# A change to a kernel

A Trainium2 kernel in raw Bass. Each change is traced through the code before it is run; then its result is given, and at the end why.

## The inputs

From the reference program:

~~~python
D_MODEL = 1024
BATCH = 1
SEQ = 512
DEPTH = 1
H_A = 8
DQK_A = D_MODEL // 16
DV_A = D_MODEL // 8
QK_A = H_A * DQK_A
V_A = H_A * DV_A
CHUNK = 64
CONV_K = 4
H_B = 8
HD_B = D_MODEL // 8
W_B = H_B * HD_B
QBLK = 128
D_FF = 4 * D_MODEL
EPS = 1e-6
IN_SIZES = (QK_A, QK_A, V_A, V_A, H_A, H_A, W_B, W_B, W_B, D_MODEL, D_MODEL)
IN_COLS = sum(IN_SIZES)
N_MIXERS = 2
RMS_EPS = 1e-6
GN_EPS = 1e-6
NEG_INF = -1e30
NSA_HEADS = 16
NSA_HEAD_DIM = 64
NSA_KV_GROUPS = 4
NSA_Q_PER_GROUP = NSA_HEADS // NSA_KV_GROUPS
NSA_WIDTH = NSA_HEADS * NSA_HEAD_DIM
NSA_KV_WIDTH = NSA_KV_GROUPS * NSA_HEAD_DIM
CMP_BLOCK = 32
CMP_STRIDE = 16
CMP_HIDDEN = 256
SLC_BLOCK = 64
SLC_TOPN = 16
SLC_Q_BLOCK = 32
WIN_SIZE = 512
WIN_Q_BLOCK = 128
FORCED_SCORE = 1e3
NSA_PROJ = NSA_WIDTH + 6 * NSA_KV_WIDTH + 3 * NSA_HEADS + 3 * NSA_WIDTH
REL_BUCKETS = 32
REL_MAX_DIST = 128
RET_HEADS = 4
RET_QK_DIM = 256
RET_V_DIM = 512
RET_QK_WIDTH = RET_HEADS * RET_QK_DIM
RET_CHUNK = 128
def setup_inputs(seed=0):
    out = dict(first_inputs(seed))
    for name, value in second_inputs(seed + 1).items():
        if name != "x":
            out[name + "_2"] = value
    return out
def setup_inputs(seed=0):
    import zlib
    import numpy as np
    out = dict(_drawn_inputs(seed))
    spreads = {}
    factors = {'b_gate': 8.0, 'sb_q_norm_g': 3.121, 'sb_k_norm_g': 2.911, 'nsa_cmp_k_pos_2': 2.681}
    for name, (base, spread) in spreads.items():
        noise = np.random.default_rng([zlib.crc32(name.encode()), seed]).standard_normal(out[name].shape)
        drawn = base * np.exp(spread * noise) if base else spread * noise
        out[name] = __import__('jax').numpy.asarray(drawn.astype(out[name].dtype))
    for name, factor in factors.items():
        out[name] = (out[name] * factor).astype(out[name].dtype)
    return out
~~~

## The kernel

This version passes the check below. Parts that the changes do not touch are left out, as marked.

~~~python
from contextlib import ExitStack
import numpy as np
import concourse.bass as bass
from concourse import mybir
ALU = mybir.AluOpType
ACT = mybir.ActivationFunctionType
AX_X = mybir.AxisListType.X
F32 = mybir.dt.float32
F32R = mybir.dt.float32r
P = 128
S = 512
D = 1024
TB = S // P
KT = D // P
SLAB = 256
EPS = 1e-6
HA = 8
DQK = 64
HB = 8
HD = 128
DFF = 4 * D
HN = 16
DH = 64
GN = 4
NCMP = 31
CSTRIDE = 16
CLEN = 32
BUCKETS = 32
NEG = -1e30
QA, KA, VA, OA, IF = 0, 512, 1024, 2048, 3072
QB, KB, VB, GA, GB = 3088, 4112, 5136, 6160, 7184
NQ, NKC, NVC, NKS, NVS, NKW, NVW, NG, NZ = 0, 1024, 1280, 1536, 1792, 2048, 2304, 2560, 2608
CAUSAL_AT = (0, 512, 1024, 896)
CAUSAL_W = (512, 384, 256, 128)
CAUSAL = 1280
ROWS_AT = (896, 1024, 512, 0)
ROWS_W = (128, 256, 384, 512)
V_MIX, V_MLP, V_PRE, V_MNORM, V_CONV, V_BGATE, V_POSK, V_POSV, V_QN, V_KN, V_ROWS = (
    0, 8, 16, 24, 32, 64, 80, 96, 112, 113, 114)
C_ID, C_TRI, C_NEG, C_MIN, C_STRIP, C_VALID, C_ALL = 0, 128, 256, 384, 512, 592, 596
REV = S + P
OH_REV, OH_W = 1024, 1024 + REV
# ... lines 43 to 49 stand in the diff
    c = np.zeros((P, C_ALL), np.float32)
    c[:, C_ID:C_ID + P] = j == s
# ... lines 52 to 68 left out
        self.eng, self.sem, self.n, self.shift = eng, sem, 0, 0
    def link(self, ins):
        ins.then_inc(self.sem, 1)
        self.n += 1
        self.eng.wait_ge(self.sem, self.n + self.shift)
def program(nc, a, out):
    with ExitStack() as ctx:
        def sem(name):
            return ctx.enter_context(nc.semaphore(name))
        base = -(-nc.sbuf_base // 64) * 64
        top = [base]
        def sb(name, shape, dt=F32, at=None):
            size = int(np.prod(shape[1:])) * 4
            if at is None:
                at = top[0]
                top[0] += -(-size // 32) * 32
                assert top[0] <= nc.sbuf_usable_end, (name, top[0])
            return nc.alloc_sbuf_tensor_at(name, shape, dt, offset=at)
        x_sb = sb("x_sb", [P, TB, D])
        act_hi = sb("act_hi", [P, KT, S], F32R)
        act_lo = sb("act_lo", [P, KT, S], F32R)
        w_raw = [sb(f"w_raw{i}", [P, KT, SLAB]) for i in range(2)]
        w_hi = [sb(f"w_hi{i}", [P, KT, SLAB], F32R) for i in range(2)]
        w_lo = [sb(f"w_lo{i}", [P, KT, SLAB], F32R) for i in range(2)]
# ... lines 93 to 99 stand in the diff
        q_b = sb("q_b", [P, HB, S], at=arena + 3 * K16)
        k_b = sb("k_b", [P, HB, S], at=arena + 4 * K16)
        v_b = sb("v_b", [P, TB, D], at=arena + K16)
# ... lines 103 to 113 left out
        later0 = sb("later0", [P, 256], at=t1 + 6144)
        attn_b = sb("attn_b", [P, CAUSAL], at=t1 + 7680)
# ... lines 116 to 122 stand in the diff
        kw = sb("kw", [P, 2, S], at=arena + K16 + 4096)
        vs = sb("vs", [P, TB, 256], at=arena + K16 + 8192)
        vw = sb("vw", [P, TB, 256], at=arena + K16 + 12288)
        o_a = sb("o_a", [P, TB, D], at=arena + 2 * K16)
# ... lines 127 to 139 left out
        y2 = sb("y2", [P, TB, D], at=arena)
        gain_bc = sb("gain_bc", [P, D], at=arena + K16)
        xo = sb("xo", [P, TB, D], at=arena + 3 * K16)
        cst = sb("cst", [P, C_ALL])
        vec_rows = sb("vec_rows", [V_ROWS, P])
        vec = sb("vec", [P, V_ROWS])
        bif = sb("bif", [32 + HA, 1])
        ones_row = sb("ones_row", [HA, S], at=arena + 3 * K16)
# ... lines 148 to 153 stand in the diff
        gates_n = sb("gates_n", [P, TB, 48])
        gate_f = sb("gate_f", [48, S], at=tile_t_at)
        table = sb("table", [BUCKETS + 1, HN])
# ... lines 157 to 159 left out
        onehot = sb("onehot", [BUCKETS + 1, OH_W], at=t1 + 4096)
        bias_rev_sb = sb("bias_rev_sb", [HN, 640], at=t1 + 4096 + 4 * OH_W)
        bias_fwd_sb = sb("bias_fwd_sb", [P, 8, HN], at=t1 + 4096 + 4 * OH_W + 2560)
# ... lines 163 to 173 left out
        ps_g = ctx.enter_context(nc.psum_tensor("ps_g", [P, 2, 512], F32))
        ps_z = ctx.enter_context(nc.psum_tensor("ps_z", [P, 1536], F32))
        ps_t = ctx.enter_context(nc.psum_tensor("ps_t", [P, 1536], F32))
        ident = cst[:, C_ID:C_ID + P]
        def col(v, k):
            return vec[:, v + k:v + k + 1]
        def row_picker(i, rows_):
            at = C_STRIP + 39 - i
            return cst[:, at:at + rows_]
# ... lines 183 to 190 stand in the diff
        tile_ready = sem("tile_ready")
        tile_free = [sem(f"tile_free{i}") for i in range(2)]
        ev_act = sem("ev_act")
# ... lines 194 to 198 left out
        vec_ready = sem("vec_ready")
        ones_ready = sem("ones_ready")
# ... lines 201 to 207 stand in the diff
        gate_dve = sem("gate_dve")
        u_ready = sem("u_ready")
# ... lines 210 to 239 left out
        nsa_in = sem("nsa_in")
        oh_mm = sem("oh_mm")
        oh_cp = sem("oh_cp")
# ... lines 243 to 266 left out
        s_pv = sem("s_pv")
        s_out = sem("s_out")
        gain_in = sem("gain_in")
        out_ready = sem("out_ready")
        out_done = sem("out_done")
        W, NW = a["w_in"], a["nsa_w_in"]
        slabs = []
        def add(kind, mat, col0, n, row0=0, w=SLAB):
# ... lines 275 to 278 left out
        N_QA = add("conv", W, QA, 4)
# ... lines 280 to 286 left out
        N_WO = add("wo", a["w_out"], 0, 4)
        N_MLP = len(slabs)
# ... lines 289 to 291 left out
        N_NQ = add("nq", NW, NQ, 4)
# ... lines 293 to 299 left out
        N_NZ = add("nz", NW, NZ, 12)
        N_NO = add("no", a["nsa_w_out"], 0, 4)
        N_ALL = len(slabs)
# ... lines 303 to 309 stand in the diff
        def tiles_of(n):
            return slabs[n][3] // P if slabs[n][4] in FEATURE else TB
# ... lines 312 to 318 stand in the diff
        act_count, dve_count = [0], [0]
        for kind in kinds:
            act_count.append(act_count[-1] + BY_ACT.get(kind, 0))
# ... lines 322 to 324 left out
        def end_tile(n):
            return tile_of[n] + tiles_of(n)
        def wait_tile_free(eng, t, r=0):
            eng.wait_ge(tile_free[t % 2], t // 2 + 1 + MLP_TILES // 2 * r)
        def split_hi(act, n, r=0):
# ... lines 330 to 334 left out
            if n >= 2:
                act.wait_ge(tile_ready, tile_of[n - 1] + MLP_TILES * r)
            nc.scalar.activation(w_hi[b][:, :, 0:w], w_raw[b][:, :, 0:w], ACT.Copy).then_inc(hi_done, 1)
        def split_lo(dve, n, r=0):
            if n >= N_ALL:
                return
            b, w = n % 2, slabs[n][3]
# ... lines 342 to 354 stand in the diff
                    o = ps_g[:, t % 2, :]
                    three = ((w_hi[b][:, k, m], hi[:, k, :]), (w_hi[b][:, k, m], lo[:, k, :]),
                             (w_lo[b][:, k, m], hi[:, k, :]))
                else:
                    o = ps_g[:, t % 2, 0:w]
                    three = ((hi[:, k, m], w_hi[b][:, k, 0:w]), (hi[:, k, m], w_lo[b][:, k, 0:w]),
                             (lo[:, k, m], w_hi[b][:, k, 0:w]))
                for j, (stationary, moving) in enumerate(three):
                    mm = nc.tensor.matmul(o, stationary, moving, start=(k == 0 and j == 0),
# ... lines 364 to 381 stand in the diff
            eng.wait_ge(ev_act, act_count[t] + k + ACT_ROUND * r)
        def after_dve(eng, t, k, r=0):
            eng.wait_ge(ev_dve, dve_count[t] + k + DVE_ROUND * r)
# ... lines 385 to 407 stand in the diff
            g, free = t % 2, tile_free[t % 2]
            f = 2 * s + i
            cols = slice(s * SLAB, (s + 1) * SLAB)
            if kind == "conv":
# ... lines 412 to 418 stand in the diff
                dst = v_a if kind == "va" else v_b
                nc.scalar.copy(dst[:, i, cols], ps_g[:, g, 0:SLAB]).then_inc(free, 1)
            elif kind == "qb":
                dst = q_b[:, f, :] if f < HB else k_b[:, f - HB, :]
                nc.scalar.copy(dst, ps_g[:, g, :]).then_inc(free, 1)
            elif kind in ("oa", "ga"):
                bias = 0.0 if kind == "oa" else half_bg[:, f:f + 1]
                nc.scalar.activation(ev_t[:, g, :], ps_g[:, g, :], ACT.Tanh, bias=bias,
                                     scale=0.5).then_inc(ev_act, 1)
            elif kind == "gb":
                nc.scalar.activation(ev_t[:, g, :], ps_g[:, g, :], ACT.Sigmoid,
                                     bias=col(V_BGATE, 8 + f)).then_inc(ev_act, 1)
                after_dve(act, t, 1)
                nc.scalar.copy(y_hi[:, f, :], ev_t[:, g, :]).then_inc(ev_act, 1)
# ... lines 433 to 436 left out
            elif kind == "nq":
# ... lines 438 to 441 left out
                ins.then_inc(free, 1)
            elif kind in ("nkc", "nvc"):
                pair = pairk if kind == "nkc" else pairv
                for e in range(2):
                    src = ps_g[64 * e:64 * e + 64, g, :]
                    nc.scalar.copy(pair[0:64, 2 * i + e, :], src)
                    ins = nc.scalar.copy(pair[64:128, 2 * i + e, 0:S - 1], src[:, 1:S])
                ins.then_inc(free, 1)
            elif kind in ("nks", "nkw"):
                dst = ks if kind == "nks" else kw
                nc.scalar.copy(dst[:, i, :], ps_g[:, g, :]).then_inc(free, 1)
            elif kind in ("nvs", "nvw"):
                dst = vs if kind == "nvs" else vw
# ... lines 455 to 460 stand in the diff
        def dve_evacuate(dve, order, n, i, r=0):
            kind, s = slabs[n][4], slabs[n][5]
            t = tile_of[n] + i
            g, free = t % 2, tile_free[t % 2]
            f = 2 * s + i
            cols = slice(s * SLAB, (s + 1) * SLAB)
            ps = ps_g[:, g, :]
# ... lines 468 to 496 left out
            elif kind == "up":
# ... lines 498 to 501 left out
                nc.vector.tensor_tensor(up_lo[:, f, :], relu_t[:, g, :], up_hi[:, f, :].bitcast(F32),
                                        ALU.subtract).then_inc(free, 1)
            elif kind in ("wo", "down"):
                tile_done(dve, t, r)
                nc.vector.tensor_tensor(x_sb[:, i, cols], x_sb[:, i, cols], ps[:, 0:SLAB], ALU.add)\
                    .then_inc(free, 1)
            elif kind == "nz":
# ... lines 509 to 512 left out
                if branch == 0:
                    nc.vector.tensor_tensor(o_a[:, i, c], o_a[:, i, c], e, ALU.mult).then_inc(free, 1)
                else:
                    o = o_b if branch == 1 else o_c
# ... lines 517 to 541 stand in the diff
            def load_slab(n):
                mat, row0, col0, w, _, _ = slabs[n]
                if n >= 2:
                    sp.wait_ge(lo_done, n - 1)
                parts = ((0, 0, 32), (32, HA, w - 32)) if n == N_IF else ((0, 0, w),)
                for at, skip, m in parts:
# ... lines 548 to 557 stand in the diff
            up_cols = a["w_up"].rearrange("(k p) n -> p k n", p=P)
            with sp.Fori(0, 4) as r:
                for j in range(MLP_SLABS):
                    n = N_MLP + j
                    sp.wait_ge(lo_done, MLP_SLABS * r + (n - 1))
                    if j < 4:
                        src = up_cols[:, :, bass.ds(r * D + j * SLAB, SLAB)]
                    else:
                        src = down_rows[:, bass.ds(r, 1), :, (j - 4) * SLAB:(j - 3) * SLAB]
                        src = src.rearrange("p q k n -> p (q k) n")
                    sp.dma_start(w_raw[n % 2][:], src).then_inc(raw_landed[n % 2], 16)
            for n in range(N_NQ, N_ALL):
                if n == N_KC:
                    wait_tile_free(sp, tile_of[N_NQ] - 1)
                    for dst, name in ((w1k, "nsa_cmp_k_w1"), (w1v, "nsa_cmp_v_w1")):
                        sp.dma_start(dst[:], a[name].rearrange("(k p) n -> p k n", p=P))\
                            .then_inc(w1_in, 16)
                    for dst, name in ((w2k, "nsa_cmp_k_w2"), (w2v, "nsa_cmp_v_w2")):
                        sp.dma_start(dst[:], a[name].rearrange("(k p) n -> p k n", p=P))\
                            .then_inc(w1_in, 16)
                load_slab(n)
            sp.wait_ge(s_pv, 32)
            sp.dma_start(gain_bc[:], a["post_gain"].partition_broadcast(P)).then_inc(gain_in, 16)
            out_rows = out.rearrange("(b p) n -> p b n", p=P)
            for b in range(TB):
                sp.wait_ge(out_ready, b + 1)
                sp.dma_start(out_rows[:, b, :], xo[:, b, :]).then_inc(out_done, 16)
            sp.wait_ge(out_done, 16 * TB)
# ... lines 586 to 606 stand in the diff
            mm_slab(pe, N_VA + 2)
            pe.wait_ge(u_ready, 1)
            pe.wait_ge(oh_cp, 2)
            for b in range(TB):
                mm = nc.tensor.transpose(ps_t[:, 1024 + b * HA:1024 + (b + 1) * HA],
                                         rows[3][:, b * P:(b + 1) * P], ident[0:HA, 0:HA])
            mm.then_inc(u_t, 1)
            mm_slab(pe, N_VA + 3)
            for h in range(HA):
                n, half, ft = N_QB + h, 64 * (h % 2), h // 2
                if h == 0:
# ... lines 618 to 620 left out
                    wait_tile_free(pe, end_tile(N_QA + 3) - 2)
# ... lines 622 to 688 left out
            for h in range(HB):
# ... lines 690 to 705 left out
                for b in range(TB):
# ... lines 707 to 713 left out
                    if b < 2:
                        mm = nc.tensor.matmul(ps_z[:, at + 2 * P:at + w], cst[:, C_NEG:C_NEG + P],
                                              (later0, later1)[b][:], start=False, stop=True,
                                              skip_group_check=True)
                mm.then_inc(b_sfx, 1)
                mm_tile(pe, n, 1, ks=range(SB_CUT, KT))
            sb_values(HB - 1)
            for n in range(N_GB, N_GB + 4):
# ... lines 722 to 740 stand in the diff
                    pe.wait_ge(w1_in, 64)
# ... lines 742 to 745 left out
                for m in range(2):
                    for k in range(16):
                        mm = nc.tensor.matmul(ps_t[:, m * 512:m * 512 + GN * NCMP],
                                              w1[:, k, m * P:(m + 1) * P], cmp_in[which][:, k, :],
                                              start=(k == 0), stop=(k == 15))
                mm.then_inc(hid_mm, 1)
            compress(0, w1k)
            wait_tile_free(pe, tile_of[N_NG])
# ... lines 754 to 838 left out
            for u in range(32):
# ... lines 840 to 854 left out
                mm.then_inc(s_t, 1)
# ... lines 856 to 860 left out
                for b in range(TB):
                    for s in range(b + 1):
                        at = (b * (b + 1) // 2 + s) * P
                        mm = nc.tensor.matmul(ps_t[:, CAUSAL + b * DH:CAUSAL + (b + 1) * DH],
                                              probs_t[:, at:at + P], values[:, s, g * DH:(g + 1) * DH],
                                              start=(s == 0), stop=(s == b))
# ... lines 867 to 893 stand in the diff
                    act_evacuate(act, n, i)
                if n == N_VA:
                    wait_tile_free(act, tile_of[N_IF])
# ... lines 897 to 899 left out
                if n == N_VA + 2:
                    act.wait_ge(gate_dve, 1)
                    nc.scalar.activation(rows[1][:], rows[1][:], ACT.Exp, scale=-1.0).then_inc(gate_act, 1)
# ... lines 903 to 966 left out
            for n in range(N_GB, N_MLP):
# ... lines 968 to 987 stand in the diff
                    act.wait_ge(kvc_mm, 1)
                for m in range(2):
                    ins = nc.scalar.activation(hid[:, m, :], ps_t[:, m * 512:m * 512 + GN * NCMP],
                                               ACT.Silu)
                ins.then_inc(hid_ready, 1)
# ... lines 993 to 999 stand in the diff
            hidden(0)
            act_evacuate(act, N_KW, 0)
# ... lines 1002 to 1024 left out
            def exps(u):
# ... lines 1026 to 1030 left out
                ins.then_inc(s_probs, 1)
            exps(0)
            for u in range(32):
# ... lines 1034 to 1036 left out
                if u:
                    act.wait_ge(s_pv, u)
                nc.scalar.copy(probs_t[:, 0:512], ps_t[:, 0:512]).then_inc(s_ta, 1)
# ... lines 1040 to 1042 left out
            for n in range(N_NZ + 8, N_NO):
                split_hi(act, n + 1)
# ... lines 1045 to 1054 stand in the diff
            order.link(nc.vector.memset(ones_row[:], 1.0))
            dve.wait_ge(vec_t, 1)
            nc.vector.tensor_copy(vec[:], ps_t[:, 0:V_ROWS]).then_inc(vec_ready, 1)
            dve.wait_ge(vec_ready, 1)
# ... lines 1059 to 1076 stand in the diff
                    order.link(nc.vector.tensor_scalar(rows[1][:], rows[2][:], 0.0, None, ALU.min))
                    order.link(nc.vector.tensor_tensor(rows[1][:], rows[1][:], rows[0][:], ALU.subtract))
# ... lines 1079 to 1086 left out
                    nc.vector.tensor_scalar(rows[0][:], rows[0][:], -1.0, None, ALU.mult).then_inc(gate_dve, 1)
                if n == N_VA + 2:
                    dve.wait_ge(u_t, 1)
                    nc.vector.tensor_copy(u_col[:], ps_t[:, 1024:1024 + TB * HA]
                                          .rearrange("p (b h) -> p b h", h=HA)).then_inc(u_col_ready, 1)
# ... lines 1092 to 1129 left out
            for h in range(HB):
# ... lines 1131 to 1135 left out
                if h == 0:
                    dve.wait_ge(a_y, HA)
                dve_evacuate(dve, order, n, 0)
                dve.wait_ge(b_sfx, h + 1)
                for b in range(TB):
                    zd = ps_z[:, CAUSAL_AT[b]:CAUSAL_AT[b] + P]
                    ins = nc.vector.tensor_tensor(zd, zd, cst[:, C_MIN:C_MIN + P], ALU.min)
                ins.then_inc(b_min, 1)
                dve_evacuate(dve, order, n, 1)
            dve.wait_ge(b_out, HB)
            for n in range(N_GB, N_MLP):
# ... lines 1147 to 1163 stand in the diff
            nc.vector.tensor_scalar(gates_n[:], ps_t[:, 1024:1024 + TB * 48]
                                    .rearrange("p (b c) -> p b c", c=48), 1.0, 0.25, ALU.add,
                                    ALU.mult).then_inc(gates_ready, 1)
# ... lines 1167 to 1232 left out
            for u in range(32):
# ... lines 1234 to 1247 left out
                dve.wait_ge(s_pv, u + 1)
                o = o_b if branch == 1 else o_c
                nc.vector.tensor_tensor(o[:, :, h * DH:(h + 1) * DH],
                                        ps_t[:, CAUSAL:CAUSAL + TB * DH].rearrange("p (b d) -> p b d", d=DH),
                                        rgate[:].unsqueeze(2).broadcast_to([P, TB, DH]),
                                        ALU.mult).then_inc(s_out, 1)
            dve.wait_ge(s_out, 32)
            for n in range(N_NZ + 8, N_NO):
                split_lo(dve, n + 1)
# ... lines 1257 to 1273 stand in the diff
            def mask_diagonals(t, keep):
                for b in range(TB):
                    d = t[:, CAUSAL_AT[b]:CAUSAL_AT[b] + P]
# ... lines 1277 to 1282 stand in the diff
            pool.dma_start(a["bias_fwd"].rearrange("(c p) h -> p c h", p=P), bias_fwd_sb[:])\
                .then_inc(bias_out, 16)
# ... lines 1285 to 1330 left out
    post_gain=("post_norm_gain_2", (D,)),
# ... lines 1332 to 1341 left out
    table = np.asarray(inputs["rel_bias_table_2"])
# ... lines 1343 to 1355 left out
~~~

## The check

Each version is built for the chip and then run in the instruction-level simulator with its race detector on. The run must end, and the outputs must be finite and agree with the reference within bounds. A version can fail by a data race, a semaphore race, a deadlock, NaN or inf, wrong values, a read of memory that it has not written, or a refusal by the build. The simulator fills memory that was never written with NaN and refuses most reads of bytes that still belong to an earlier tile. The race detector takes semaphore waits and drains, with what follows from them, as order. Queue order serves between TensorE's matmuls and transposes, except in the row-tile case below; on another engine it does not order a compute instruction's write after an earlier compute instruction's read, whatever the distance. It also counts as data races, when nothing orders them, two engines on one PSUM bank and 32-partition quadrant, reads included; two matmuls from different row tiles of one tiling mode into one bank and quadrant; and two Pool instructions in which different Q7 cores both read or both write the same 16 partitions, the cores being counted from each operand's start partition. A wait on an engine's compute instruction covers its earlier compute instructions. Most reads of SBUF or PSUM bytes last written under another tensor's name are refused, padding included.

## Change 1, to the kernel above

~~~diff
--- before.py
+++ after.py
@@ -43,7 +43,7 @@
 VEC_PARTS = (("mix_g", (V_MIX, 8)), ("mlp_g", (V_MLP, 8)), ("pre_g", (V_PRE, 8)),
              ("mnorm_g", (V_MNORM, 8)), ("conv_w", (V_CONV, 32)), ("b_gate", (V_BGATE, 16)),
              ("pos_k", (V_POSK, 16)), ("pos_v", (V_POSV, 16)), ("qn_g", (V_QN, 1)), ("kn_g", (V_KN, 1)))
-N_VEC = len(VEC_PARTS) + 2
+ACT_VECS = 5
 def constants():
     j = np.arange(P)[:, None]
     s = np.arange(P)[None, :]
@@ -93,7 +93,9 @@
         arena = top[0]
         K16 = 16384
         top[0] += 6 * K16
-        xn = sb("xn", [P, TB, D], at=arena + 4 * K16)
+        diag = sb("diag", [P, TB, P], at=arena + 2 * K16)
+        squares = [sb(f"squares{b}", [P, D], at=arena + 2 * K16 + 2048 + 4096 * b if b < 3
+                      else arena + 5 * K16) for b in range(TB)]
         qk_a = sb("qk_a", [P, 8, S], at=arena)
         v_a = sb("v_a", [P, TB, D], at=arena + K16)
         y_f = sb("y_f", [P, 8, S], at=arena + 2 * K16)
@@ -116,7 +118,6 @@
         stat_row = sb("stat_row", [16, S], at=t1 + 5120)
         up_hi = sb("up_hi", [P, KT, S], F32R, at=arena)
         up_lo = sb("up_lo", [P, KT, S], F32R, at=arena + K16)
-        xn2 = sb("xn2", [P, TB, D], at=arena + 2 * K16)
         relu_t = sb("relu_t", [P, 2, S], at=arena + 3 * K16)
         qn = sb("qn", [P, 8, S], at=arena)
         ks = sb("ks", [P, 2, S], at=arena + K16)
@@ -148,6 +149,7 @@
         u_col = sb("u_col", [P, TB, HA])
         ssq = sb("ssq", [P, 4, TB])
         rstd = sb("rstd", [P, 4, TB])
+        ssq_y = sb("ssq_y", [P, TB, 4])
         ev_t = sb("ev_t", [P, 2, S])
         tile_t_at = top[0]
         tile_t = [sb(f"tile_t{i}", [P, S]) for i in range(2)]
@@ -183,8 +185,9 @@
         def spread(i, k, m=P):
             return cst[0:k, C_ID + i:C_ID + i + 1].broadcast_to([k, m])
         const_in = sem("const_in")
-        x_in = sem("x_in")
+        x_in = [sem(f"x_in{b}") for b in range(TB)]
         vec_in = sem("vec_in")
+        vec_in_pool = sem("vec_in_pool")
         raw_landed = [sem(f"raw_landed{i}") for i in range(2)]
         hi_done = sem("hi_done")
         lo_done = sem("lo_done")
@@ -201,7 +204,10 @@
         sq_done = sem("sq_done")
         var_ready = sem("var_ready")
         std_ready = sem("std_ready")
-        xn_ready = sem("xn_ready")
+        diag_ready = sem("diag_ready")
+        norm_done = sem("norm_done")
+        norm_hi = sem("norm_hi")
+        norm_lo = sem("norm_lo")
         gates_mm = sem("gates_mm")
         gates_ready = sem("gates_ready")
         gate_act = sem("gate_act")
@@ -303,7 +309,7 @@
         MLP_SLABS = 8
         SB_CUT = 4
         FEATURE = {"conv", "if", "ng", "qb", "oa", "ga", "gb", "up", "nq", "nkc", "nvc", "nks", "nkw"}
-        BY_ACT = {"norm": 1, "oa": 1, "ga": 1, "gb": 2, "up": 2, "nz": 1}
+        BY_ACT = {"norm": 1, "no": 1, "oa": 1, "ga": 1, "gb": 2, "up": 2, "nz": 1}
         BY_DVE = {"conv": 1, "gb": 1, "up": 1}
         norm_before = {N_QA, N_MLP, N_NQ, N_NO}
         tile_of, norm_tile_of, kinds = {}, {}, []
@@ -312,7 +318,7 @@
         for n in range(N_ALL):
             if n in norm_before:
                 norm_tile_of[n] = len(kinds)
-                kinds += ["norm"] * KT
+                kinds += ["norm"] * 2
             tile_of[n] = len(kinds)
             kinds += [slabs[n][4]] * tiles_of(n)
         tile_of[N_ALL] = len(kinds)
@@ -342,13 +348,16 @@
             dve.wait_ge(hi_done, n + 1 + MLP_SLABS * r)
             nc.vector.tensor_tensor(w_lo[b][:, :, 0:w], w_raw[b][:, :, 0:w],
                                     w_hi[b][:, :, 0:w].bitcast(F32), ALU.subtract).then_inc(lo_done, 1)
-        def mm_tile(pe, n, i, first_tile=None, hi=act_hi, lo=act_lo, r=0, ks=range(KT)):
+        def mm_tile(pe, n, i, first_tile=None, hi=act_hi, lo=act_lo, r=0, ks=range(KT),
+                    activation_ready=None):
             t, kind = tile_of[n] + i, slabs[n][4]
             b, w = n % 2, slabs[n][3]
             pe.wait_ge(lo_done, n + 1 + MLP_SLABS * r)
             wait_tile_free(pe, t - 2, r)
             m = slice(i * P, (i + 1) * P)
             for k in ks:
+                if activation_ready is not None and i == 0:
+                    activation_ready(k)
                 if first_tile is not None and i == 0 and (t - first_tile - k) % 2:
                     wait_tile_free(pe, first_tile + k, r)
                 if kind in FEATURE:
@@ -364,18 +373,39 @@
                                           stop=(k == KT - 1 and j == 2))
             if ks[-1] == KT - 1:
                 mm.then_inc(tile_ready, 1)
-        def mm_slab(pe, n, first_tile=None, hi=act_hi, lo=act_lo, r=0):
+        def mm_slab(pe, n, first_tile=None, hi=act_hi, lo=act_lo, r=0, activation_ready=None):
             for i in range(tiles_of(n)):
-                mm_tile(pe, n, i, first_tile, hi, lo, r)
-        def transposed_tiles(pe, n, src):
-            for k in range(KT):
-                t = norm_tile_of[n] + k
-                if t >= 2:
-                    wait_tile_free(pe, t - 2)
-                for b in range(TB):
-                    mm = nc.tensor.transpose(ps_g[:, t % 2, b * P:(b + 1) * P],
-                                             src[:, b, k * P:(k + 1) * P], ident)
-                mm.then_inc(tile_ready, 1)
+                mm_tile(pe, n, i, first_tile, hi, lo, r, activation_ready=activation_ready)
+        def feature_bank(n, k):
+            if k < 6:
+                return (ps_z, ps_t)[k // 3][:, k % 3 * 512:(k % 3 + 1) * 512]
+            return ps_g[:, (norm_tile_of[n] + k - 6) % 2, :]
+        def feature_tiles(pe, n, src, which, scaled, block_ready):
+            t0 = norm_tile_of[n]
+            def turn(b, ks):
+                for k in ks:
+                    moving = diag[:, b, :] if scaled else ident
+                    mm = nc.tensor.matmul(feature_bank(n, k)[:, b * P:(b + 1) * P],
+                                          src[:, b, k * P:(k + 1) * P], moving, start=True, stop=True)
+                    if b == TB - 1:
+                        mm.then_inc(norm_done if k < 6 else tile_ready, 1)
+            for b in range(TB - 1):
+                block_ready(b)
+                turn(b, range(6))
+            for k in (6, 7):
+                if t0 >= 2:
+                    wait_tile_free(pe, t0 + k - 6 - 2)
+                for b in range(TB - 1):
+                    turn(b, (k,))
+            block_ready(TB - 1)
+            turn(TB - 1, range(KT))
+        def features_ready(pe, n, which):
+            def wait(k):
+                if k < 6:
+                    pe.wait_ge(norm_lo, 6 * which + k + 1)
+                else:
+                    wait_tile_free(pe, norm_tile_of[n] + k - 6)
+            return wait
         def tile_done(eng, t, r=0):
             eng.wait_ge(tile_ready, t + 1 + MLP_TILES * r)
         def after_act(eng, t, k, r=0):
@@ -385,23 +415,27 @@
         m0, m1 = tile_of[N_MLP], tile_of[N_MLP + MLP_SLABS]
         ACT_ROUND = act_count[m1] - act_count[m0]
         DVE_ROUND = dve_count[m1] - dve_count[m0]
-        def act_norm_tile(act, n, k, gain):
-            t = norm_tile_of[n] + k
-            tile_done(act, t)
+        def act_feature_tile(act, n, k, which, gain):
+            if k < 6:
+                act.wait_ge(norm_done, 6 * which + k + 1)
+            else:
+                tile_done(act, norm_tile_of[n] + k - 6)
             scale = 1.0 if gain is None else col(gain, k)
-            nc.scalar.activation(act_hi[:, k, :], ps_g[:, t % 2, :], ACT.Copy,
-                                 scale=scale).then_inc(ev_act, 1)
-        def dve_norm_tile(dve, n, k, gain):
-            t = norm_tile_of[n] + k
-            after_act(dve, t, 1)
+            nc.scalar.activation(act_hi[:, k, :], feature_bank(n, k), ACT.Copy,
+                                 scale=scale).then_inc(norm_hi if k < 6 else ev_act, 1)
+        def dve_feature_tile(dve, n, k, which, gain):
+            t = norm_tile_of[n] + k - 6
+            if k < 6:
+                dve.wait_ge(norm_hi, 6 * which + k + 1)
+            else:
+                after_act(dve, t, 1)
+            src, hi = feature_bank(n, k), act_hi[:, k, :].bitcast(F32)
             if gain is None:
-                ins = nc.vector.tensor_tensor(act_lo[:, k, :], ps_g[:, t % 2, :],
-                                              act_hi[:, k, :].bitcast(F32), ALU.subtract)
+                ins = nc.vector.tensor_tensor(act_lo[:, k, :], src, hi, ALU.subtract)
             else:
-                ins = nc.vector.scalar_tensor_tensor(act_lo[:, k, :], ps_g[:, t % 2, :], col(gain, k),
-                                                     act_hi[:, k, :].bitcast(F32), ALU.mult,
+                ins = nc.vector.scalar_tensor_tensor(act_lo[:, k, :], src, col(gain, k), hi, ALU.mult,
                                                      ALU.subtract)
-            ins.then_inc(tile_free[t % 2], 1)
+            ins.then_inc(norm_lo if k < 6 else tile_free[t % 2], 1)
         def act_evacuate(act, n, i, r=0):
             kind, s = slabs[n][4], slabs[n][5]
             t = tile_of[n] + i
@@ -412,7 +446,7 @@
                 after_dve(act, t, 1)
                 nc.scalar.activation(qk_a[:, f, :], conv_t[:, g, :], ACT.Silu).then_inc(free, 1)
                 return
-            if kind in ("if", "wo", "down", "no"):
+            if kind in ("if", "wo", "down"):
                 return
             tile_done(act, t, r)
             if kind in ("va", "vb"):
@@ -455,6 +489,9 @@
                 nc.scalar.copy(dst[:, i, :], ps_g[:, g, 0:SLAB]).then_inc(free, 1)
             elif kind == "ng":
                 nc.scalar.activation(gate_f[:], ps_g[0:48, g, :], ACT.Tanh, scale=0.5).then_inc(free, 1)
+            elif kind == "no":
+                nc.scalar.activation(ev_t[:, g, 0:SLAB], ps_g[:, g, 0:SLAB], ACT.Square,
+                                     accum_out=ssq_y[:, i, s:s + 1]).then_inc(ev_act, 1)
             elif kind == "nz":
                 nc.scalar.activation(ev_t[:, g, 0:SLAB], ps_g[:, g, 0:SLAB], ACT.Tanh,
                                      scale=0.5).then_inc(ev_act, 1)
@@ -517,25 +554,31 @@
                     order.link(nc.vector.tensor_tensor(e, e, o[:, i, c], ALU.mult))
                     nc.vector.tensor_tensor(o_a[:, i, c], o_a[:, i, c], e, ALU.add).then_inc(free, 1)
             elif kind == "no":
-                tile_done(dve, t)
-                nc.vector.tensor_copy(y2[:, i, cols], ps[:, 0:SLAB]).then_inc(free, 1)
-        def act_norm(act, which, src, scratch, before):
-            before()
-            for b in range(TB):
-                nc.scalar.activation(scratch[:, b, :], src[:, b, :], ACT.Square,
-                                     accum_out=ssq[:, which, b:b + 1]).then_inc(sq_done, 1)
-            act.wait_ge(var_ready, which + 1)
-            nc.scalar.activation(rstd[:, which, :], ssq[:, which, :], ACT.Sqrt).then_inc(std_ready, 1)
-        def dve_norm(dve, order, which, src, scratch):
-            dve.wait_ge(sq_done, TB * (which + 1))
-            nc.vector.tensor_scalar(ssq[:, which, :], ssq[:, which, :], 1.0 / D, EPS, ALU.mult,
-                                    ALU.add).then_inc(var_ready, 1)
-            dve.wait_ge(std_ready, which + 1)
-            order.link(nc.vector.reciprocal(rstd[:, which, :], rstd[:, which, :]))
-            if src is not None:
-                for b in range(TB):
-                    nc.vector.tensor_scalar(scratch[:, b, :], src[:, b, :], rstd[:, which, b:b + 1],
-                                            None, ALU.mult).then_inc(xn_ready, 1)
+                after_act(dve, t, 1)
+                nc.vector.tensor_tensor(y2[:, i, cols], ps[:, 0:SLAB], gain_bc[:, cols], ALU.mult)\
+                    .then_inc(free, 1)
+        NORM_PARTS = ((0, TB - 1), (TB - 1, TB))
+        def act_rms(act, which, block_there):
+            for p, (b0, b1) in enumerate(NORM_PARTS):
+                for b in range(b0, b1):
+                    block_there(b)
+                    ins = nc.scalar.activation(squares[b][:], x_sb[:, b, :], ACT.Square,
+                                               accum_out=ssq[:, which, b:b + 1])
+                ins.then_inc(sq_done, 1)
+                act.wait_ge(var_ready, 2 * which + p + 1)
+                nc.scalar.activation(rstd[:, which, b0:b1], ssq[:, which, b0:b1],
+                                     ACT.Sqrt).then_inc(std_ready, 1)
+        def dve_rms(dve, order, which):
+            for p, (b0, b1) in enumerate(NORM_PARTS):
+                dve.wait_ge(sq_done, 2 * which + p + 1)
+                v = ssq[:, which, b0:b1]
+                nc.vector.tensor_scalar(v, v, 1.0 / D, EPS, ALU.mult, ALU.add).then_inc(var_ready, 1)
+                dve.wait_ge(std_ready, 2 * which + p + 1)
+                r = rstd[:, which, b0:b1]
+                order.link(nc.vector.reciprocal(r, r))
+                for b in range(b0, b1):
+                    nc.vector.tensor_scalar(diag[:, b, :], ident, rstd[:, which, b:b + 1], None,
+                                            ALU.mult).then_inc(diag_ready, 1)
         block = ctx.enter_context(nc.Block())
         @block.sync
         def _(sp):
@@ -548,10 +591,9 @@
                     src = mat[row0:row0 + D, col0 + skip:col0 + skip + m]
                     sp.dma_start(w_raw[n % 2][:, :, at:at + m], src.rearrange("(k p) n -> p k n", p=P))\
                         .then_inc(raw_landed[n % 2], 16)
-            sp.dma_start(cst[:], a["cst"]).then_inc(const_in, 16)
             x_rows = a["x"].rearrange("(b p) n -> p b n", p=P)
             for b in range(TB):
-                sp.dma_start(x_sb[:, b, :], x_rows[:, b, :]).then_inc(x_in, 16)
+                sp.dma_start(x_sb[:, b, :], x_rows[:, b, :]).then_inc(x_in[b], 16)
             for n in range(N_MLP):
                 load_slab(n)
             down_rows = a["w_down"].rearrange("(q k p) n -> p q k n", k=KT, p=P)
@@ -586,21 +628,24 @@
         @block.tensor
         def _(pe):
             pe.wait_ge(const_in, 16)
-            pe.wait_ge(vec_in, 16 * N_VEC)
+            pe.wait_ge(vec_in, 16 * ACT_VECS)
+            pe.wait_ge(vec_in_pool, 16 * (len(VEC_PARTS) - ACT_VECS + 2))
             nc.tensor.transpose(ps_t[:, 0:V_ROWS], vec_rows[:], ident[0:V_ROWS, 0:V_ROWS]).then_inc(vec_t, 1)
-            pe.wait_ge(nsa_in, 32)
-            nc.tensor.matmul(ps_t[0:HN, 512:1024], table[:], onehot[:, OH_REV:OH_REV + 512],
-                             start=True, stop=True)
-            nc.tensor.matmul(ps_t[0:HN, 1024:1152], table[:], onehot[:, OH_REV + 512:OH_REV + 640],
-                             start=True, stop=True)
-            for c in range(8):
-                mm = nc.tensor.matmul(ps_t[:, 1152 + HN * c:1152 + HN * (c + 1)],
-                                      onehot[:, c * P:(c + 1) * P], table[:], start=True, stop=True)
-            mm.then_inc(oh_mm, 1)
-            pe.wait_ge(xn_ready, TB)
-            transposed_tiles(pe, N_QA, xn)
+            pe.wait_ge(vec_ready, 1)
+            feature_tiles(pe, N_QA, x_sb, 0, True, lambda b: pe.wait_ge(diag_ready, b + 1))
             for n in range(N_QA, N_QA + 4):
-                mm_slab(pe, n, norm_tile_of[N_QA] if n == N_QA else None)
+                mm_slab(pe, n, activation_ready=features_ready(pe, n, 0) if n == N_QA else None)
+                if n == N_QA:
+                    pe.wait_ge(nsa_in, 32)
+                    nc.tensor.matmul(ps_t[0:HN, 512:1024], table[:], onehot[:, OH_REV:OH_REV + 512],
+                                     start=True, stop=True)
+                    nc.tensor.matmul(ps_t[0:HN, 1024:1152], table[:],
+                                     onehot[:, OH_REV + 512:OH_REV + 640], start=True, stop=True)
+                    for c in range(8):
+                        mm = nc.tensor.matmul(ps_t[:, 1152 + HN * c:1152 + HN * (c + 1)],
+                                              onehot[:, c * P:(c + 1) * P], table[:], start=True,
+                                              stop=True)
+                    mm.then_inc(oh_mm, 1)
             mm_slab(pe, N_IF)
             mm_slab(pe, N_VA)
             mm_slab(pe, N_VA + 1)
@@ -722,19 +767,16 @@
                 mm_slab(pe, n)
             for n in range(N_WO, N_WO + 4):
                 mm_slab(pe, n, tile_of[N_GB] if n == N_WO else None, y_hi, y_lo)
-            pe.wait_ge(xn_ready, 2 * TB)
-            transposed_tiles(pe, N_MLP, xn2)
-            for k in range(KT):
-                wait_tile_free(pe, norm_tile_of[N_MLP] + k)
+            feature_tiles(pe, N_MLP, x_sb, 1, True, lambda b: pe.wait_ge(diag_ready, TB + b + 1))
             with pe.Fori(0, 4) as r:
                 for j in range(4):
-                    mm_slab(pe, N_MLP + j, r=r)
+                    mm_slab(pe, N_MLP + j, r=r,
+                            activation_ready=features_ready(pe, N_MLP, 1) if j == 0 else None)
                 for j in range(4, MLP_SLABS):
                     mm_slab(pe, N_MLP + j, tile_of[N_MLP] if j == 4 else None, up_hi, up_lo, r=r)
-            pe.wait_ge(xn_ready, 3 * TB)
-            transposed_tiles(pe, N_NQ, xn2)
+            feature_tiles(pe, N_NQ, x_sb, 2, True, lambda b: pe.wait_ge(diag_ready, 2 * TB + b + 1))
             for n in range(N_NQ, N_KS + 1):
-                mm_slab(pe, n, norm_tile_of[N_NQ] if n == N_NQ else None)
+                mm_slab(pe, n, activation_ready=features_ready(pe, n, 2) if n == N_NQ else None)
             def compress(which, w1):
                 pe.wait_ge(cmp_ready, which + 1)
                 if which == 0:
@@ -867,27 +909,22 @@
                 mm.then_inc(s_pv, 1)
             for n in range(N_NZ + 8, N_NZ + 12):
                 mm_slab(pe, n)
-            wait_tile_free(pe, end_tile(N_NZ + 11) - 2)
-            wait_tile_free(pe, end_tile(N_NZ + 11) - 1)
-            transposed_tiles(pe, N_NO, o_a)
+            feature_tiles(pe, N_NO, o_a, 3, False,
+                          lambda b: wait_tile_free(pe, tile_of[N_NZ + 11] + b))
             for n in range(N_NO, N_NO + 4):
-                mm_slab(pe, n, norm_tile_of[N_NO] if n == N_NO else None)
+                mm_slab(pe, n, activation_ready=features_ready(pe, n, 3) if n == N_NO else None)
         @block.scalar
         def _(act):
             order = Order(act, act_order)
-            for name, row0 in VEC_PARTS:
+            act.dma_start(cst[:], a["cst"]).then_inc(const_in, 16)
+            for name, row0 in VEC_PARTS[:ACT_VECS]:
                 r0, k = row0
                 act.dma_start(vec_rows[r0:r0 + k, :], a[name]).then_inc(vec_in, 16)
-            for c in range(2):
-                act.dma_start(bif[32 * c:32 * c + HA, :], a["b_if"][HA * c:HA * (c + 1), :])\
-                    .then_inc(vec_in, 16)
-            act.dma_start(table[:], a["table"]).then_inc(nsa_in, 16)
-            act.dma_start(onehot[:], a["onehot"]).then_inc(nsa_in, 16)
+            act_rms(act, 0, lambda b: act.wait_ge(x_in[b], 16))
             split_hi(act, 0)
-            act_norm(act, 0, x_sb, xn, lambda: act.wait_ge(x_in, 16 * TB))
             act.wait_ge(vec_ready, 1)
             for k in range(KT):
-                act_norm_tile(act, N_QA, k, V_MIX)
+                act_feature_tile(act, N_QA, k, 0, V_MIX)
             for n in range(N_QA, N_QB):
                 split_hi(act, n + 1)
                 for i in range(tiles_of(n)):
@@ -968,20 +1005,17 @@
                 split_hi(act, n + 1)
                 for i in range(tiles_of(n)):
                     act_evacuate(act, n, i)
-            def both_free(t):
-                wait_tile_free(act, t - 2)
-                wait_tile_free(act, t - 1)
-            act_norm(act, 1, x_sb, xn2, lambda: both_free(end_tile(N_WO + 3)))
+            act_rms(act, 1, lambda b: wait_tile_free(act, tile_of[N_WO + 3] + b))
             for k in range(KT):
-                act_norm_tile(act, N_MLP, k, V_MLP)
+                act_feature_tile(act, N_MLP, k, 1, V_MLP)
             with act.Fori(0, 4) as r:
                 for j in range(MLP_SLABS):
                     split_hi(act, N_MLP + j + 1, r)
                     for i in range(tiles_of(N_MLP + j)):
                         act_evacuate(act, N_MLP + j, i, r)
-            act_norm(act, 2, x_sb, xn2, lambda: both_free(end_tile(N_NQ - 1)))
+            act_rms(act, 2, lambda b: wait_tile_free(act, tile_of[N_NQ - 1] + b))
             for k in range(KT):
-                act_norm_tile(act, N_NQ, k, V_PRE)
+                act_feature_tile(act, N_NQ, k, 2, V_PRE)
             def hidden(which):
                 act.wait_ge(hid_mm, which + 1)
                 if which:
@@ -993,7 +1027,7 @@
             for n in range(N_NQ, N_KS + 1):
                 split_hi(act, n + 1)
                 if n == N_KC:
-                    wait_tile_free(act, norm_tile_of[N_NQ] + KT - 1)
+                    wait_tile_free(act, norm_tile_of[N_NQ] + 1)
                 for i in range(tiles_of(n)):
                     act_evacuate(act, n, i)
             split_hi(act, N_KW + 1)
@@ -1045,10 +1079,15 @@
                 for i in range(tiles_of(n)):
                     act_evacuate(act, n, i)
             for k in range(KT):
-                act_norm_tile(act, N_NO, k, None)
+                act_feature_tile(act, N_NO, k, 3, None)
             for n in range(N_NO, N_ALL):
                 split_hi(act, n + 1)
-            act_norm(act, 3, y2, xo, lambda: both_free(end_tile(N_ALL - 1)))
+                for i in range(tiles_of(n)):
+                    act_evacuate(act, n, i)
+                    if n == N_ALL - 1:
+                        act.wait_ge(var_ready, 6 + i + 1)
+                        r = rstd[:, 3, i:i + 1]
+                        nc.scalar.activation(r, r, ACT.Sqrt).then_inc(std_ready, 1)
         @block.vector
         def _(dve):
             order = Order(dve, dve_order)
@@ -1059,18 +1098,19 @@
             order.link(nc.vector.tensor_scalar(gq_s[:], col(V_QN, 0), HD ** -0.5, None, ALU.mult))
             nc.vector.tensor_scalar(mn_q[:], vec[:, V_MNORM:V_MNORM + HA], 0.25, None, ALU.mult)
             order.link(nc.vector.tensor_scalar(half_bg[:], vec[:, V_BGATE:V_BGATE + HA], 0.5, None, ALU.mult))
+            dve_rms(dve, order, 0)
             split_lo(dve, 0)
-            dve_norm(dve, order, 0, x_sb, xn)
-            dve.wait_ge(oh_mm, 1)
-            nc.vector.tensor_copy(bias_rev_sb[:], ps_t[0:HN, 512:1152]).then_inc(oh_cp, 1)
-            nc.vector.tensor_copy(bias_fwd_sb[:], ps_t[:, 1152:1152 + 8 * HN]
-                                  .rearrange("p (c h) -> p c h", h=HN)).then_inc(oh_cp, 1)
             for k in range(KT):
-                dve_norm_tile(dve, N_QA, k, V_MIX)
+                dve_feature_tile(dve, N_QA, k, 0, V_MIX)
             for n in range(N_QA, N_QB):
                 split_lo(dve, n + 1)
                 for i in range(tiles_of(n)):
                     dve_evacuate(dve, order, n, i)
+                if n == N_QA:
+                    dve.wait_ge(oh_mm, 1)
+                    nc.vector.tensor_copy(bias_rev_sb[:], ps_t[0:HN, 512:1152]).then_inc(oh_cp, 1)
+                    nc.vector.tensor_copy(bias_fwd_sb[:], ps_t[:, 1152:1152 + 8 * HN]
+                                          .rearrange("p (c h) -> p c h", h=HN)).then_inc(oh_cp, 1)
                 if n == N_VA:
                     wait_tile_free(dve, tile_of[N_IF])
                     dve.wait_ge(gate_act, 1)
@@ -1147,17 +1187,17 @@
                 split_lo(dve, n + 1)
                 for i in range(tiles_of(n)):
                     dve_evacuate(dve, order, n, i)
-            dve_norm(dve, order, 1, x_sb, xn2)
+            dve_rms(dve, order, 1)
             for k in range(KT):
-                dve_norm_tile(dve, N_MLP, k, V_MLP)
+                dve_feature_tile(dve, N_MLP, k, 1, V_MLP)
             with dve.Fori(0, 4) as r:
                 for j in range(MLP_SLABS):
                     split_lo(dve, N_MLP + j + 1, r)
                     for i in range(tiles_of(N_MLP + j)):
                         dve_evacuate(dve, order, N_MLP + j, i, r)
-            dve_norm(dve, order, 2, x_sb, xn2)
+            dve_rms(dve, order, 2)
             for k in range(KT):
-                dve_norm_tile(dve, N_NQ, k, V_PRE)
+                dve_feature_tile(dve, N_NQ, k, 2, V_PRE)
             for n in range(N_NQ, N_KS + 1):
                 split_lo(dve, n + 1)
             dve.wait_ge(gates_mm, 1)
@@ -1257,17 +1297,22 @@
                 for i in range(tiles_of(n)):
                     dve_evacuate(dve, order, n, i)
             for k in range(KT):
-                dve_norm_tile(dve, N_NO, k, None)
+                dve_feature_tile(dve, N_NO, k, 3, None)
+            dve.wait_ge(gain_in, 16)
             for n in range(N_NO, N_ALL):
                 split_lo(dve, n + 1)
                 for i in range(tiles_of(n)):
                     dve_evacuate(dve, order, n, i)
-            dve_norm(dve, order, 3, None, None)
-            dve.wait_ge(gain_in, 16)
-            for b in range(TB):
-                order.link(nc.vector.scalar_tensor_tensor(y2[:, b, :], y2[:, b, :], rstd[:, 3, b:b + 1],
-                                                          gain_bc[:], ALU.mult, ALU.mult))
-                nc.vector.tensor_tensor(xo[:, b, :], y2[:, b, :], x_sb[:, b, :], ALU.add).then_inc(out_ready, 1)
+                    if n == N_ALL - 1:
+                        r = rstd[:, 3, i:i + 1]
+                        order.link(nc.vector.tensor_reduce(r, ssq_y[:, i, :], AX_X, ALU.add))
+                        nc.vector.tensor_scalar(r, r, 1.0 / D, EPS, ALU.mult, ALU.add)\
+                            .then_inc(var_ready, 1)
+                        dve.wait_ge(std_ready, 6 + i + 1)
+                        order.link(nc.vector.reciprocal(r, r))
+                        wait_tile_free(dve, tile_of[n] + i)
+                        nc.vector.scalar_tensor_tensor(xo[:, i, :], y2[:, i, :], r, x_sb[:, i, :],
+                                                       ALU.mult, ALU.add).then_inc(out_ready, 1)
         @block.gpsimd
         def _(pool):
             order = Order(pool, pool_order)
@@ -1277,6 +1322,14 @@
                     ins = nc.gpsimd.affine_select(out=d, in_=d, compare_op=keep, fill=0.0, base=0,
                                                   pattern=[[1, P]], channel_multiplier=-1)
                 return ins
+            for name, row0 in VEC_PARTS[ACT_VECS:]:
+                r0, k = row0
+                pool.dma_start(vec_rows[r0:r0 + k, :], a[name]).then_inc(vec_in_pool, 16)
+            for c in range(2):
+                pool.dma_start(bif[32 * c:32 * c + HA, :], a["b_if"][HA * c:HA * (c + 1), :])\
+                    .then_inc(vec_in_pool, 16)
+            pool.dma_start(table[:], a["table"]).then_inc(nsa_in, 16)
+            pool.dma_start(onehot[:], a["onehot"]).then_inc(nsa_in, 16)
             pool.wait_ge(oh_cp, 2)
             pool.dma_start(a["bias_rev"], bias_rev_sb[:].unsqueeze(1).broadcast_to([HN, P, REV]))\
                 .then_inc(bias_out, 16)
~~~

### Trace

1. Hunks in order.
- N_VEC becomes ACT_VECS = 5.
- `xn`, `xn2` go. `diag` (2048 B at arena+2·K16) and four `squares` (4096 B each) come.
- `ssq_y` [P,4,4] is new.
- `x_in` becomes four semaphores. `vec_in_pool`, `diag_ready`, `norm_done`, `norm_hi`, `norm_lo` are new, and `xn_ready` goes.
- BY_ACT gets "no": 1. Norm tiles per norm fall from 8 to 2.
- mm_tile and mm_slab take `activation_ready`. `transposed_tiles` becomes `feature_tiles` over all eight banks.
- The norm evacuations, the "no" evacuation and the rms helpers are rewritten.
- SP loses the cst DMA to ACT. Vectors, bif, table and onehot are split between the ACT and Pool queues.
- PE moves the onehot matmuls behind slab N_QA, and DVE moves their copies likewise.
- The final norm is done per block.

2. Setup DMAs. ACT issues 5 on `vec_in`: 80 = 16·5. Pool issues 10−5 = 5 plus 2 for bif on `vec_in_pool`: 112 = 16·(10−5+2). `nsa_in` has 2, giving 32. Every wait is on the full total, so partial completions cannot satisfy it, which is what the Trainium skill's DMA page asks for. `bif` readers are reached through PE's wait, `vec_t` and DVE. DVE reads `ident` for `diag` after `vec_t`, and PE had waited `const_in`. Closed.

3. Feature banks. k = 0..2 are the three banks of ps_z, 3..5 those of ps_t, 6..7 those of ps_g. Each matmul writes 128 columns with start and stop both True. A start clears bits for the bank but not data (PSUM page), and nothing accumulates, so the neighbouring block's columns survive. The product is src.T @ diag, that is x[t,f]·rstd[t] at [f,t], which is the old transpose of the scaled x. Both operands are F32 in SBUF with K = M = N = 128. Legal.

4. First norm. `vec_rows` is transposed into ps_t[:, 0:114], bank k = 3. Can a feature matmul overwrite it before DVE copies it? `pe.wait_ge(vec_ready, 1)` closes this. For block 0, ACT waits `x_in[0]`. After blocks 0, 1, 2 `sq_done` is 1; DVE raises `var_ready` to 1, ACT `std_ready` to 1, DVE links the reciprocal and writes diag 0..2. PE reads x_sb and diag after `diag_ready` ≥ b+1, which carries `x_in` transitively. Block 3 repeats with values 2, and `diag_ready` is 4.

5. Counts. For which = 1, var/std/sq are 3, 4; for which = 2, 5, 6. The final norm uses 6+i+1 = 7..10 on var and std. `norm_done`, `norm_hi`, `norm_lo` advance by 6 per norm: waits 6·which+k+1, the last being 24. Each of these has one incrementing engine. k = 6, 7 use tile_ready/ev_act/tile_free, matching two "norm" tiles with one ev_act each. Two tiles keep the ps_g parity alternating.

6. Evacuation. ACT reads bank k after `norm_done`, and DVE reads it after `norm_hi`, while ACT moves to bank k+1. PE finishes bank k with block 3 before incrementing. The engines therefore meet on no bank. act_hi's old readers are earlier PE instructions and DVE's subtractions in the norm before, for which PE had waited; both are covered by `norm_done`.

7. First slab, tile 0: mm_tile waits tile_free of norm tile 0, then per k `norm_lo` ≥ k+1, and for k = 7 norm tile 1. Tile 1 follows in PE order. In the MLP loop, round 1 and later meet these fixed waits already satisfied. The head wait `t-2` with r points at the preceding round's matching tile. ACT_ROUND starts at tile_of[N_MLP], after the norm tiles, so it does not count them.

8. Moved onehot matmuls write ps_t columns 512..1280, banks of k = 4 and 5. Does DVE still read them? Slab N_QA waited `norm_lo` for all k < 6, and each of those follows ACT's read. DVE copies after its N_QA evacuation and `oh_mm`; PE needs nothing further from DVE to issue them, so there is no cycle. The later write to ps_t[:, 1024...] waits `oh_cp` 2.

9. SBUF overlap. `squares` 0..2 end at arena+2·K16+14336, inside that 16 KiB. `squares3` is at arena+5·K16. `onehot` is at t1+4096 with 6656 B. If t1 is arena+5·K16, the two abut without overlap, but t1's definition is left out. onehot now lives through the evacuation of N_QA; `conv_t`'s address is left out too. A conv scratch at t1+4096 or above would spoil it; no printed line places one there.

10. Second norm: ACT waits tile_of[N_WO+3]+b, so block 0 is squared while PE still runs wo tiles reading y_hi and y_lo. Their addresses are left out. If either lay in arena+2·K16 there would be a race; the printed occupant there is y_f. x_sb block b is complete at that tile, since slab 3 is its last column slice. Third norm: N_NQ−1 tile b likewise. Banks used before are free, since `diag_ready` carries DVE's earlier reads and, through `std_ready`, ACT's.

11. Fourth norm: PE waits tile_of[N_NZ+11]+b, incremented by DVE's last write into o_a block b, and earlier slabs' columns precede it. That DVE chain also follows ACT's nz activations, so earlier readers of ps_z and ps_t are covered.

12. "no" tiles: ACT squares ps_g into ev_t and `ssq_y[:, i, s]`; DVE waits after_act, then multiplies by gain_bc after `gain_in`. One PSUM operand. ev_t's slot was last read by DVE in the nz tiles, or last written by ACT's own Square, before tile t−2 was freed. On the last slab, tile i: DVE reduces four sums, links, scales and increments var_ready; ACT takes the Sqrt before its evacuation of i+1; DVE takes the reciprocal. `wait_tile_free(dve, tile_of[n] + i)` orders the y2 write before its read. Result y·g·r + x, with the sum of squares from ungained y: the same value as before. No cycle: PE's tile i+2 needs only tile i freed, which precedes the exchange.

13. Same-engine write after read: xo's area is written after `std_ready`, which returns from an ACT instruction that waited for DVE, so DVE's older reads are ordered. SP's w1 loads wait tile_of[N_NQ]−1, the k = 7 tile, after PE's last diag read. ACT's N_KC wait now names norm tile +1, also the last one.

14. No printed line fails. The riskiest access is the early write of squares while wo runs, together with onehot's longer life; both rest partly on unprinted addresses. Among printed accesses, the reuse of ps_t for onehot is riskiest, and it is closed by `pe.wait_ge(norm_lo, 6 * which + k + 1)`. The forecast is a pass.

Verdict before the run: it passes the check (chance of passing: 77 in 100).

### Result

The version deadlocked.

~~~text
DeadlockException: Deadlock detected!
simulate(): machine quiescent with 44 timeline(s) still parked — deadlock:
  core 0 I-10872: parked on SemWait { wait: SyncWait { sync_type: semaphore, id: 194, ant_name: Some("gain_in"), wait_mode: sem_ge_imm, wait_value: Some(16), wait_reg: None }, receive_overhead_ns: 11 }
  core 0 I-11203: parked on SemWait { wait: SyncWait { sync_type: semaphore, id: 96, ant_name: Some("barrier_Pool_Activation_PE_DVE_SP_gather"), wait_mode: sem_ge_imm, wait_value: Some(4), wait_reg: None }, receive_overhead_ns: 8 }
  core 0 I-355: parked on SemWait { wait: SyncWait { sync_type: semaphore, id: 110, ant_name: Some("lo_done"), wait_mode: sem_ge_imm, wait_value: Some(94), wait_reg: None }, receive_overhead_ns: 0 }
  core 0 I-7482: parked on SemWait { wait: SyncWait { sync_type: semaphore, id: 112, ant_name: Some("tile_free0"), wait_mode: sem_ge_imm, wait_value: Some(138), wait_reg: None }, receive_overhead_ns: 29 }
  core 0 I-7495: park
~~~

## Trying a fix

The message, cut after five lines, shows a ring. DVE is parked at `dve.wait_ge(gain_in, 16)`, which the change put before the N_NO loop. SP raises `gain_in` only after every `load_slab`. Slab widths likely give N_NO = 92 and N_ALL = 96: `load_slab(95)` waits `lo_done` 94, the increment of `split_lo(dve, 93)`, which stands just behind DVE's wait. `tile_free0` 138 names tile 274, likely the first "no" tile; PE needs it for tile 276, and DVE has not evacuated it. The barrier line is an engine already finished. A repair is to let slab 93 be split before DVE waits, yet keep the wait before the first `gain_bc` read. Moving the wait behind that split keeps the DMA's place and its `s_pv` guard.

~~~diff
--- before.py
+++ after.py
@@ -1299,7 +1299,8 @@
             for k in range(KT):
                 dve_feature_tile(dve, N_NO, k, 3, None)
-            dve.wait_ge(gain_in, 16)
             for n in range(N_NO, N_ALL):
                 split_lo(dve, n + 1)
+                if n == N_NO:
+                    dve.wait_ge(gain_in, 16)
                 for i in range(tiles_of(n)):
                     dve_evacuate(dve, order, n, i)
~~~

ACT's `split_hi` of slab 93 needs neither `gain_in` nor a "no" tile, so DVE's split raises `lo_done` to 94. SP then loads the last slab and the gain, and DVE evacuates tile 274 after the full 16. No count or address changes, and the wait still precedes every `gain_bc` read. What remains is a fault behind the deadlock: the per-block final exchange, or an overlap of `squares` with a tensor whose address is left out. A pass is likelier. Chance of passing: 84 in 100.

The patched version passed the check.

The pass confirms that DVE's wait was one blocking link of the ring and that nothing hidden behind it fails this check; the patched version was not run on a chip. It cures the fault and gives nothing up: the gain DMA keeps its place, and the wait still precedes the first `gain_bc` read. Slab numbers 92 and 96 and PE's tile 276 rest partly on left-out lines. "The barrier line is an engine already finished" is only likely, since no printed line of the kernel shows that semaphore.

## Why change 1 failed

The deciding rule comes from the code: two in-order engine streams deadlock when each waits for an increment that stands behind the other's wait. Before the change DVE split all the "no" slabs ahead of its `gain_in` wait, so SP's loads never depended on it. A chip would hang too (not run); the Trainium skill's page on debugging hangs names an unsatisfiable set of semaphore waits as a cause.

The trace in hindsight. Step 12 went wrong. It says DVE "multiplies by gain_bc after `gain_in`" and then "No cycle: PE's tile i+2 needs only tile i freed". The wait was treated as satisfied without looking for its increment; the cycle check covered PE and ACT but never SP. Step 1 also omits that this wait moved.

The printed code showed it. SP's `sp.wait_ge(s_pv, 32)` and the gain DMA stand after the whole loop ending in `load_slab(n)`, and `load_slab` contains `sp.wait_ge(lo_done, n - 1)`. Four slabs start at N_NO, and only the first of them was split before the wait, so the fourth load could not start.

Step 14's "No printed line fails" was therefore false, and so was its forecast of a pass. It ranked address overlaps and the reuse of ps_t as the main risks; the failure was in none of the places it named, and the patched version passed with all of them unchanged.

To carry over. When a change moves a wait earlier in one engine's stream, find the instruction that meets it and list every wait ahead of that instruction on its own queue. Here the DMA queue's weight loads, two buffers deep, depended on the very engine that had been made to wait.
